# A change to a kernel

A Trainium2 kernel in raw Bass for eight cores. Each change is traced through the code before it is run; then its result is given, and at the end why.

## The inputs

From the reference program:

~~~python
D_MODEL = 2048
BATCH = 16
SEQ = 2048
DEPTH = 1
PLE_DIM = 256
GLA_HEADS = 4
GLA_DK = D_MODEL // 16
GLA_DV = D_MODEL // 8
GLA_RANK = 16
GLA_TAU = 16.0
GLA_CHUNK = 64
SWA_Q_HEADS = 16
SWA_KV_HEADS = 4
SWA_HEAD_DIM = D_MODEL // 32
WINDOW = 128
D_FF = 4 * D_MODEL
EPS = 1e-6
NEG = -1e30
BRANCH_A_WIDTH = GLA_HEADS * GLA_DV
BRANCH_B_WIDTH = SWA_Q_HEADS * SWA_HEAD_DIM
SPLIT_SIZES = [
    GLA_HEADS * GLA_DK,
    GLA_HEADS * GLA_DK,
    GLA_HEADS * GLA_DV,
    GLA_HEADS * GLA_DV,
    GLA_RANK,
    SWA_Q_HEADS * SWA_HEAD_DIM,
    SWA_KV_HEADS * SWA_HEAD_DIM,
    SWA_KV_HEADS * SWA_HEAD_DIM,
    D_MODEL,
    D_MODEL,
]
IN_WIDTH = sum(SPLIT_SIZES)
SPLITS = [int(s) for s in np.cumsum(SPLIT_SIZES)[:-1]]
kernel_name = "hybrid_gla_swa_sink_alibi_block"
def setup_inputs(seed: int = 0) -> dict:
    key = jax.random.key(seed)
    ks = jax.random.split(key, 20)
    f32 = jnp.float32
    def nrm(k, shape, scale):
        return jax.random.normal(k, shape, f32) * scale
    def gain(k, shape):
        return 1.0 + 0.05 * jax.random.normal(k, shape, f32)
    return {
        "x": nrm(ks[0], (BATCH, SEQ, D_MODEL), 1.0),
        "p": nrm(ks[1], (DEPTH, BATCH, SEQ, PLE_DIM), 1.0),
        "norm_mix": gain(ks[2], (DEPTH, D_MODEL)),
        "w_in": nrm(ks[3], (DEPTH, D_MODEL, IN_WIDTH), D_MODEL ** -0.5),
        "w_decay": nrm(ks[4], (DEPTH, GLA_RANK, GLA_HEADS * GLA_DK), GLA_RANK ** -0.5),
        "b_decay": nrm(ks[5], (DEPTH, GLA_HEADS * GLA_DK), 0.1),
        "gla_norm": gain(ks[6], (DEPTH, GLA_DV)),
        "attn_sinks": nrm(ks[7], (DEPTH, SWA_Q_HEADS), 0.5),
        "w_branch_a": nrm(ks[8], (DEPTH, BRANCH_A_WIDTH, D_MODEL), BRANCH_A_WIDTH ** -0.5),
        "w_branch_b": nrm(ks[9], (DEPTH, BRANCH_B_WIDTH, D_MODEL), BRANCH_B_WIDTH ** -0.5),
        "w_out": nrm(ks[10], (DEPTH, D_MODEL, D_MODEL), D_MODEL ** -0.5),
        "norm_mlp": gain(ks[11], (DEPTH, D_MODEL)),
        "w_up": nrm(ks[12], (DEPTH, D_MODEL, D_FF), D_MODEL ** -0.5),
        "w_down": nrm(ks[13], (DEPTH, D_FF, D_MODEL), D_FF ** -0.5),
        "norm_ple": gain(ks[14], (DEPTH, D_MODEL)),
        "w_ple_gate": nrm(ks[15], (DEPTH, D_MODEL, D_MODEL), D_MODEL ** -0.5),
        "w_ple_proj": nrm(ks[16], (DEPTH, PLE_DIM, D_MODEL), PLE_DIM ** -0.5),
        "norm_final": gain(ks[17], (D_MODEL,)),
    }
~~~

## The kernel

This version passes the check below. Parts that the changes do not touch are left out, as marked.

~~~python
import numpy as np
import concourse.bass as bass
import concourse.mybir as mybir
from concourse.bass_utils import run_bass_kernel_spmd
from collections import namedtuple
F32 = mybir.dt.float32
I32 = mybir.dt.int32
BF16 = mybir.dt.bfloat16
AF = mybir.ActivationFunctionType
ALU = mybir.AluOpType
AX = mybir.AxisListType
D = 2048
T = 512
EPS = 1e-6
N_CORES = 8
SLOPES = [2.0 ** (-8.0 * (h + 1) / 16.0) for h in range(16)]
C_GAIN, C_SINK, C_GN, C_TRI, C_DIST, C_ID, C_END = 0, 64, 80, 336, 464, 720, 848
A_QT, A_KT, A_VT, A_G2 = 0, 4096, 8192, 16384
A_YAT, A_YBT = 24576, 32768
A_PB0, A_PTB0, A_T = 40960, 45056, 49152
A_ACT, A_ASUM, A_XB = 0, 16384, 36864
A_Y, A_Z, A_US = 55296, 59392, 63488
A_ACT1, A_H0, A_R0 = 16384, 32768, 65536
A_X1, A_X1B = 40960, 24576
A_END = 67584
PIECE = 1024
NSTG = 4
SLAB = 4608
SLAB7 = 7168
PAIR_SLAB = 9216
PIECE7 = 1792
RING1 = 26880
RING0 = RING1 - NSTG * PIECE * 2
CONV_SHARE = (0.04, 0.2, 0.38, 0.38)
NLD = 8
W_OF = {2: 0, 5: 256, 6: 512, 7: 768, 1: 1024, 3: 1280, 4: 1536}
Step = namedtuple("Step", "kind t a banks tmp slab first last n")
class Values:
    def __init__(self, nc, counted):
        self.nc = nc
        self.counted = counted
        self.value = {}
        self.count = {}
        self.sems = {}
    def sem(self, name):
        if name not in self.sems:
            self.sems[name] = self.nc.alloc_semaphore(name)
        return self.sems[name]
    def up(self, name, *keys, by=1):
        self.count[name] = self.count.get(name, 0) + by
        for k in keys:
            assert k not in self.value, k
            self.value[k] = (name, self.count[name])
        return self.sem(name), by
    def at(self, *key):
        if self.counted is None:
            return self.sem("pe_dense"), 1
        name, n = self.counted[key]
        return self.sem(name), n
def slab_plan():
    plan = []
    def simple(name, w, c0, kc=16, ncols=256, r0=0):
        plan.append((name, [(w, r0, kc, c0, ncols, 0, ncols)]))
# ... lines 64 to 97 left out
def slab_len(pcs):
    return max(off - off % rl + kc * rl for (_, _, kc, _, _, off, rl) in pcs)
def is_mlp(name):
    return name[:2] in ("up", "dn")
# ... lines 102 to 114 left out
def quadrants(base):
    return ((base, 1, 0), (base + 256, 0, 0), (base + 512, 1, 1), (base + 768, 0, 1))
# ... lines 117 to 134 left out
def cast_engine(name, p):
    if is_mlp(name):
        return ("pool", "act", "pool", "act")[p]
    if name[:2] in ("wo", "pg"):
        return ("pool", "act", "pool", "act", "act")[p]
    return ("pool", "pool", "act", "pool", "pool")[p]
def sum_engine(p):
    return ("dve", "pool", "dve", "dve")[p]
class Order:
    def __init__(self, nt, tps):
# ... lines 145 to 151 left out
        self.seven = [mlp[i] and i // self.ns > 1 for i in range(nt * self.ns)]
        self.pair = [mlp[i] and i // self.ns == 1 for i in range(nt * self.ns)]
        self.lens = [PAIR_SLAB if self.pair[i] else SLAB7 if self.seven[i] else slab_len(self.plan[i % self.ns][1])
                     for i in range(nt * self.ns)]
        self.staged = [i // self.ns <= self.conv[i % self.ns] for i in range(nt * self.ns)]
        self.wb = [i // self.ns == self.conv[i % self.ns] and i // self.ns + 1 < nt for i in range(nt * self.ns)]
        self.items = []
        self.sp_items = []
# ... lines 160 to 179 left out
    def put(self, time, kind, t, *a, d=0, ab=0, tmp=0, slab=None, first=False, last=False):
        self.items.append((time, (kind, t, a, d, ab, tmp, slab, first, last)))
    def sp(self, time, kind, *a):
        self.sp_items.append((time, (kind,) + a))
    def is7(self, t, name):
        return self.seven[t * self.ns + self.sid[name]]
    def squares(self, s):
        kind, a = s.kind, s.a
# ... lines 188 to 200 left out
    def square_order(self):
        self.turn, turns = {}, []
        for s in self.steps:
            for which, k in self.squares(s):
                if k > 0:
                    n = len(turns)
                    self.turn[s.t, which, k] = (n % 2, turns[n - 2] if n >= 2 else None)
                    turns.append((s.t, which, k))
    def first_use(self):
        seen = set()
        self.opens = set()
        for s in self.steps:
            if s.kind in ("up", "dn", "ub", "db"):
                q = 0 if s.kind in ("up", "ub") else s.a[0]
                k = (s.kind, s.t, q)
                if k not in seen:
                    seen.add(k)
                    self.opens.add((s.kind, s.t) + s.a)
    def group(self, kind, t, *a, dur=3.46, slab=None, of=None, first=False, last=False, ab=0, tmp=0):
        i = None if slab is None else (t if of is None else of) * self.ns + self.sid[slab]
        if first:
            self.slab_start[i] = self.clock
        self.clock += dur
        self.put(self.clock, kind, t, *a, d=1, ab=ab, tmp=tmp, slab=i, first=first, last=last)
        return self.clock
    def mixer(self, t):
        t0 = self.clock
        put = self.put
# ... lines 229 to 328 left out
        put = self.put
# ... lines 330 to 344 left out
        put = self.put
# ... lines 346 to 358 left out
                put(e + (2.6 if j < 7 else 1.6), "um", t, q, j)
                put(e + 3.15, "asum", t, q, j)
            if q == 3:
                d0 = self.clock
            for j in range(8):
                b, e = self.block("db", t, q, j, slab="dn%d_%d" % (q, j))
                put(b + 1.8, "dy", t, q, j)
                put(b + 3.6, "dz", t, q, j)
                put(e + 0.1, "dx", t, q, j)
        if nxt:
            n = t + 1
            for i in range(2):
                self.sp(m0 + 4.0 + i, "xb", n, i)
                self.sp(m0 + 64.0 + 16.0 * i, "xb", n, 2 + i)
                self.sp(d0 + 32.0 + 20.0 * i, "xb", n, 4 + i)
            for k in range(8):
                put(m0 + 30.0 + 5.0 * k, "nsq", n, k)
                put(m0 + 100.0 + 5.0 * k, "nsq", n, 8 + k)
            put(m0 + 159.0, "rms", n, "mix", ab=1)
            for k in range(8):
                put(d0 + 3.0 + 4.0 * k, "na", n, 8 + k)
                put(d0 + 66.0 + 4.0 * k, "na", n, k)
    def gated(self, t):
        put = self.put
        p0 = self.clock
        put(p0 + 7.81, "rms", t, "ple", ab=1)
        for j in range(8):
            for c in range(2):
                f = 2 * j + c
                e = self.group("pg", t, f, dur=3.9, slab="pg%d" % j, first=c == 0, last=c == 1, ab=1, tmp=1)
                put(max(e + 0.02, p0 + 7.82 + 0.01 * f), "pge", t, f)
        put(self.clock + 0.1, "pgl", t)
    def pair_gated(self):
        put = self.put
        p0 = self.clock
        put(p0 + 3.91, "rms", 0, "ple", ab=1)
        put(p0 + 11.6, "rms", 1, "ple", ab=1)
        for n in range(4):
            self.sp(p0 + 1.0 + 8.0 * n, "xb", 2, n)
        for k in range(16):
            put(p0 + 22.0 + 4.2 * k, "nsq", 2, k)
        put(p0 + 95.0, "rms", 2, "mix", ab=1)
        for n in range(18):
            if n == 8:
                n0 = self.clock
            for t in range(2):
                j = n - 2 * t
                for c in range(2):
                    if 0 <= j < 8:
                        e = self.group("pg", t, 2 * j + c, dur=3.9, slab="pg%d" % j, of=1, first=c + t == 0,
                                       last=c + t == 2, ab=1, tmp=1)
                        put(e + 0.02, "pge", t, 2 * j + c)
            if n == 7:
                e0 = self.clock
                put(e0 - 7.7, "pgl", 0)
                put(e0 + 10.0, "rms", 0, "fin", ab=1)
        put(self.clock + 0.1, "pgl", 1)
        for n, k in enumerate((8, 9, 10, 11, 12, 13, 14, 15, 0, 1, 2, 3, 4, 5, 6, 7)):
            put(n0 + 1.0 + 0.85 * n, "na", 2, k)
    def block(self, kind, t, *a, slab, tmp=0):
        i = t * self.ns + self.sid[slab]
        self.slab_start[i] = b = self.clock
        self.clock += 6.13
        self.put(b + 0.01, kind, t, *a, d=4, tmp=tmp, slab=i, first=True, last=True)
        return b, self.clock
    def tail(self):
        t = self.nt - 1
        self.put(self.end + 1.0, "rms", t, "fin", ab=1)
        for n, k in enumerate((8, 9, 10, 11, 12, 13, 14, 15, 0, 1, 2, 3, 4, 5, 6, 7)):
            self.put(self.end + 2.0 + n, "fn", t, k)
        for n, g in enumerate((2, 3, 0, 1)):
            self.sp(self.end + 100.0 + n, "out", t, g)
    def loads(self):
        self.piece = {}
        self.pieces = []
        self.uses = sorted(self.slab_start, key=lambda i: self.slab_start[i])
        for i in self.uses:
            t, s = divmod(i, self.ns)
            start = self.slab_start[i]
            if self.staged[i]:
                ln = 4 * PIECE if self.pair[i] else self.lens[i]
                for p in range((ln + PIECE - 1) // PIECE):
                    self.piece[i, p] = len(self.pieces)
                    self.pieces.append((i, p))
                    self.sp(start - 24.0 + 0.1 * p, "stg", i, p)
                    if self.pair[i]:
                        self.put(start - 9.0 + 1.7 * p, "wsum", t, i, p, sum_engine(p))
                    else:
                        self.put(start - 9.0 + 1.7 * p, "cast", t, i, p, cast_engine(self.names[s], p))
                if self.wb[i]:
                    self.sp(start + (2.0 if self.pair[i] else -3.0), "wb", i)
            else:
                self.sp(start - 20.5, "ld", i)
        self.n_pieces = [sum((i, p) in self.piece for p in range(5)) for i in range(self.nt * self.ns)]
    def ring(self):
        self.off, self.over, self.stage_before, self.over_stage = {}, {}, {}, {}
        pos, live, pieces, known = 0, [], [], set()
        for n, i in enumerate(self.uses):
            for p in range(5 if self.staged[i] else 0):
                if (i, p) in self.piece:
                    b = self.piece[i, p] % NSTG
                    c = RING0 + 2 * PIECE * b
                    self.over_stage[i, p] = [x[0] for x in live if x[1] < c + 2 * PIECE and x[2] > c
                                             and (x[0], b) not in known]
                    known.update((j, b) for j in self.over_stage[i, p])
                    pieces.append((i, p))
            lent = not any(self.staged[x] for x in self.uses[n:n + 5])
            cap = RING1 if lent else RING0
            ln = self.lens[i]
            if pos + ln > cap:
                pos = 0
            hit = [x for x in live if x[1] < pos + ln and x[2] > pos]
            live = [x for x in live if x not in hit] + [(i, pos, pos + ln)]
            self.off[i] = pos
            self.over[i] = [x[0] for x in hit]
            self.stage_before[i] = pieces[-NSTG:] if pos + ln > RING0 else []
            pos += ln
    def number(self):
        nd = na = nf = nb = 0
        out = []
        held = {}
        of = {"uy": "ub", "uz": "ub", "uw": "ub", "ux": "ub", "uc": "ub", "um": "ub", "dy": "db", "dz": "db", "dx": "db",
              "upe": "up", "pge": "pg"}
        for _, (kind, t, a, d, ab, tmp, slab, first, last) in self.items:
            if kind in of:
                banks, f, n = held[of[kind], t, a]
                out.append(Step(kind, t, a, banks, f, None, False, False, n))
                continue
            banks, f, n = [], [], None
            if kind in ("ub", "db"):
                n = nb
                nb += 1
                if n % 2:
                    d, ab = 0, 4
            for _ in range(d):
                banks.append((nd % 4, nd // 4))
                nd += 1
            for _ in range(ab):
                banks.append((4 + na % 4, na // 4))
                na += 1
            for _ in range(tmp):
                f.append((nf % 4, nf // 4))
                nf += 1
            held[kind, t, a] = (banks, f, n)
            out.append(Step(kind, t, a, banks, f, slab, first, last, n))
        return out
def evac_engine(kind, n):
    if kind in ("q", "k"):
        return "act" if n % 2 == 0 else "dve"
    if kind == "v":
        return "dve" if n % 4 == 3 else "act"
    if kind == "sq":
        return "act" if n % 2 == 0 else "dve"
    return {"gz": "act", "sk": "act", "sv": "dve"}[kind]
def emit(nc, counted, n_seq, seq_len):
    NT = n_seq * seq_len // T
    TPS = seq_len // T
    order = Order(NT, TPS)
    NS = order.ns
    V = Values(nc, counted)
    up, at = V.up, V.at
    last_t = NT - 1
    x_d = nc.dram_tensor("x", [NT, 128, 16, T], F32, kind="ExternalInput").ap()
    p_d = nc.dram_tensor("p", [NT, 128, 2, T], F32, kind="ExternalInput").ap()
    cst_d = nc.dram_tensor("cst", [128, C_END], F32, kind="ExternalInput").ap()
    wdx_d = nc.dram_tensor("wdx", [17, 512], F32, kind="ExternalInput").ap()
    wgz_f = nc.dram_tensor("wgz_f", [128, 256], F32, kind="ExternalInput").ap()
    wf = nc.dram_tensor("wf", [NS, 128, SLAB], F32, kind="ExternalInput").ap()
    out_d = nc.dram_tensor("out", [NT, 128, 16, T], F32, kind="ExternalOutput").ap()
    wsc = nc.dram_tensor("wsc", [NS, 128, SLAB7], BF16).ap()
    h_d = nc.dram_tensor("h_parked", [128, 16, T], F32).ap()
    A = nc.alloc_sbuf_tensor
    hT = A("hT", [128, 16, T], F32)
    U = [A("u%d" % i, [128, 16, T], BF16) for i in range(2)]
    ring = A("ring", [128, RING1], BF16)
    cst = A("cst_sb", [128, C_END], F32)
    smask = A("smask", [128, T], BF16)
    identb = A("identb", [128, 128], BF16)
    onesb = A("onesb", [128, 128], BF16)
    wdec = A("wdec", [32, 512], BF16)
    wgz = A("wgz", [128, 16, 16], BF16)
# ... lines 540 to 552 left out
    banks = [nc.alloc_psum_tensor("bank%d" % i, [128, 512], F32) for i in range(8)]
    def view(base, off, nbytes, dt, pat=None, **kw):
        flat = base[:] if len(base.shape) == 2 else base[:].rearrange("p a b -> p (a b)")
        if base.dtype != BF16:
            flat = flat.bitcast(BF16)
        a = flat[:, off // 2:(off + nbytes) // 2]
        if dt != BF16:
            a = a.bitcast(dt)
        if pat:
            a = a.rearrange(pat, **kw)
        return a
    def av(off, nbytes, dt, pat=None, **kw):
        return view(arena, off, nbytes, dt, pat, **kw)
    AB = "p (a b) -> p a b"
# ... lines 567 to 606 left out
    def bcast(ap, n):
        return bass.AP(ap.tensor, ap.offset, [list(ap.ap[0]), [0, n]] + [list(d) for d in ap.ap[1:]])
    def gain(n, k):
        return gains[:, 16 * n + k:16 * n + k + 1]
    def slab(i):
        return ring[:, order.off[i]:order.off[i] + order.lens[i]]
    def slab3(i, kc, n):
        return slab(i)[:, 0:kc * n].rearrange("p (k c) -> p k c", k=kc)
    def span(i, p):
        return PIECE * p, min(PIECE * (p + 1), 4 * PIECE if order.pair[i] else order.lens[i])
    def weights7(i, m, kk):
        c = PIECE7 * (kk // 2) + W_OF[m] + 128 * (kk % 2)
        return slab(i)[:, c:c + 128]
    def weights_plain(i, c, k):
        p, o = k // 4, 128 * (k // 2 % 2)
        if c == k % 2:
            o += PIECE7 * p + W_OF[3 if c == 0 else 4]
        else:
            o += SLAB7 + 512 * p + (0 if c else 256)
        return slab(i)[:, o:o + 128]
    def u_sums(t):
        return view(U[1 - t % 2], 0, 16384, BF16, AB, a=8), us1
    def act_sums():
        return asum[:, :, 0:1024], asum[:, :, 1024:1280]
    def moving(nat, sums, m, kk):
        ab, corner = sums
        if m == 1:
            return corner[:, kk, :]
        if m == 2:
            return nat[:, 2 * kk, 0:256]
        if m == 5:
            return nat[:, 2 * kk + 1, 256:512]
        return ab[:, kk, 256 * {4: 0, 3: 1, 6: 2, 7: 3}[m]:256 * {4: 0, 3: 1, 6: 2, 7: 3}[m] + 256]
    def corners(pair):
        ap = pair.rearrange("p a b -> p (a b)")
        return bass.AP(ap.tensor, ap.offset, [list(ap.ap[0]), [768, 2], [1, 256]])
    def middle(pair):
        return pair.rearrange("p a b -> p (a b)")[:, 256:768]
    def quads(ap, o, step):
        return bass.AP(ap.tensor, ap.offset + o, [list(ap.ap[0]), [step, 2], [1, 256]])
    def twice(ap):
        return bass.AP(ap.tensor, ap.offset, [list(ap.ap[0]), [0, 2], [1, 256]])
    def two(ap):
        return ap.rearrange("p (a b) -> p a b", a=2)
    def resid(t):
        return h0 if t == 0 else hT
    def next_x(t, k):
        if t == 1:
            return x1[0][:, k, :] if k < 12 else x1[1][:, k - 12, :]
        return x2[:, k, :] if t == 2 else xb[:, k % 8, :]
    def per_layer(t):
        return svx[:, 0:4, :].rearrange("p a b -> p (a b)").rearrange("p (k c) -> p k c", k=2) if t == 1 else pT[:]
    def rstd_of(t, which):
        if (t, which) in ((0, "mlp"), (1, "ple")):
            return r0
        return rB[:, 0 if which == "mix" else 1, :]
    def sum_of(t, which):
        if (t, which) in ((1, "ple"), (2, "mix")):
            return rB[:, 0, :]
        return fin1 if (t, which) == (1, "fin") else acc[:]
    def before(t, which):
        early = {(1, "mix"): None, (0, "mlp"): (1, "mix"), (1, "mlp"): (0, "mlp"), (0, "ple"): (1, "mlp"),
                 (1, "ple"): (0, "ple"), (2, "mix"): (1, "ple"), (0, "fin"): (2, "mix"), (1, "fin"): (0, "fin")}
        if (t, which) in early:
            return early[t, which]
        if which == "mlp":
            return (t - 1, "fin")
        if which == "mix":
            return (t - 1, "mlp")
        if which == "ple":
            return (t + 1, "mix") if t < last_t else (t, "mlp")
        return (t, "ple")
    def stored(t, g):
        return ("park", g) if t == 1 else ("out", t - 1, g)
    def tok(m):
        return slice(m * 128, (m + 1) * 128)
    def key0(t, m):
        return 128 if t % TPS == 0 and m == 0 else 0
    def sq_scratch(t):
        return sqTs[1 - t % 2], (zz0s[1 - t % 2], zz1)
    def pe_program(pe):
        def open_bank(b):
            if b[1] > 0:
                pe.wait_ge(*at("bank", b[0], b[1] - 1))
            return banks[b[0]]
        def open_slab(s):
            i = s.slab
            if not s.first:
                return
            if order.staged[i]:
                for p in range(order.n_pieces[i]):
                    pe.wait_ge(*at("cast1" if order.pair[i] else "cast", i, p))
            else:
                pe.wait_ge(*at("ld", i))
        def keys_of(s, *more):
            return more + ((("slab", s.slab),) if s.last else ())
        def dense(s, lhs, rhs, kc, n_out=128, arrives=None):
            pb = open_bank(s.banks[0])
            open_slab(s)
            for k in range(kc):
                if arrives is not None:
                    arrives(k)
                ins = pe.matmul(pb[0:n_out, :], lhsT=lhs(k), rhs=rhs(k), start=(k == 0), stop=(k == kc - 1))
            ins.then_inc(*up("pe_dense", *keys_of(s, ("mm", s.kind, s.t) + s.a)))
        def dense_tok(s, u, m0):
            pb = open_bank(s.banks[0])
            open_slab(s)
            w = slab3(s.slab, 16, 256)
            for half in range(2):
                for k in range(16):
                    ins = pe.matmul(pb[:, 256 * half:256 * half + 256], lhsT=u[:, k, tok(m0 + half)], rhs=w[:, k, :],
                                    start=(k == 0), stop=(k == 15))
            ins.then_inc(*up("pe_dense", *keys_of(s, ("mm", s.kind, s.t) + s.a)))
        def seven(s, nat, sums, arrives):
            X, Z, W, R = [banks[b[0]] for b in s.banks]
# ... lines 722 to 726 left out
            def product(m, kks):
                for kk in kks:
                    if kk == 0 and m in opens:
                        open_bank(s.banks[opens[m]])
                    ins = pe.matmul(place[m], lhsT=weights7(s.slab, m, kk), rhs=moving(nat, sums, m, kk),
                                    start=(kk == 0 and m in opens), stop=(kk == 7 and m in (3, 2, 1, 6)))
                return ins
# ... lines 734 to 756 left out
                def arrives(k, n=a[0]):
                    if kind == "q" and n == 0:
                        pe.wait_ge(*at("na", t, k))
# ... lines 760 to 783 left out
                def arrives(k, n=a[0]):
                    if n == 0:
                        pe.wait_ge(*at("mg", t, k))
# ... lines 787 to 789 left out
                def arrives(k):
                    if opens:
                        pe.wait_ge(*at("u1", t, k))
                dense(s, lambda k: weights_plain(s.slab, a[1] % 2, k), lambda k: u[:, k, :], 16, arrives=arrives)
            elif kind == "ub":
                def arrives(kk):
                    pe.wait_ge(*at("usum", t, kk))
# ... lines 797 to 799 left out
                def arrives(k, q=a[0]):
                    if opens:
                        pe.wait_ge(*at("act", t, q, k))
# ... lines 803 to 805 left out
                def arrives(kk, q=a[0]):
                    pe.wait_ge(*at("asum", t, q, kk))
# ... lines 808 to 930 left out
                        ins = pe.matmul(py[:, 64 * jj:64 * jj + 64], lhsT=PTb[kvp][:, 2 * jj + hh, :],
                                        rhs=svx[:, m + hh, 64 * kv:64 * kv + 64], start=(n == 0),
                                        stop=(n == len(halves) - 1))
                ins.then_inc(*up("pe_swa", ("spv", t, un)))
            elif kind == "sytr":
                m = a[0]
                ptb = open_bank(s.banks[0])[:, :].bitcast(BF16)
                pe.wait_ge(*at("ybn", t, 2 * m))
                pe.wait_ge(*at("ybn", t, 2 * m + 1))
                for c in range(8):
                    ins = pe.transpose(ptb[:, 128 * c:128 * c + 128], ybn[m % 2][:, 128 * c:128 * c + 128], identb[:])
                ins.then_inc(*up("pe_swa", ("sytr", t, m)))
    def act_program(act):
        def square(t, which, k):
            if k == 0:
                if (t, which) == (1, "ple"):
                    act.wait_ge(*at("na", 1, 7))
                elif (t, which) == (0, "fin"):
                    act.wait_ge(*at("acc", 0, "ple", 15))
                elif (t, which) == (1, "fin"):
                    act.wait_ge(*at("go_done", 1))
                elif (t, which) == (2, "mlp"):
                    act.wait_ge(*at("acc", 0, "fin", 15))
                elif before(t, which) is not None:
                    act.wait_ge(*at("acc", *before(t, which), 15))
                dst = sum_of(t, which)
            else:
                buf, old = order.turn[t, which, k]
                if old is not None:
                    act.wait_ge(*at("acc", *old))
                dst = sqf[:, buf, :]
            src = next_x(t, k) if which == "mix" else hT[:, k, :] if which == "mlp" else resid(t)[:, k, :]
            act.activation(out=dst, in_=src, func=AF.Square).then_inc(*up("act_square", ("sq2", t, which, k)))
        for k in range(16):
            if k % 4 == 0:
                act.wait_ge(*at("x0", k // 4))
            if k >= 3:
                act.wait_ge(*at("sq0mm", k - 3))
            act.activation(out=fA[:, 1 + k % 3, :].bitcast(BF16)[:, 0:T], in_=hT[:, k, :],
                           func=AF.Square).then_inc(*up("act_square", ("sq0", k)))
        act.wait_ge(*at("sq0mm", 15))
        act.activation(out=rB[:, 0, :], in_=banks[7][:, :], func=AF.Ln, bias=EPS, scale=1.0 / D).then_inc(
            *up("act_norm", ("ln0",)))
        act.wait_ge(*at("ln0"))
        act.activation(out=rB[:, 0, :], in_=rB[:, 0, :], func=AF.Exp, scale=-0.5).then_inc(
            *up("act_norm", ("rstd", 0, "mix")))
        for s in order.steps:
            kind, t, a = s.kind, s.t, s.a
            if kind == "start" and t == 2:
                act.wait_ge(*at("acc", 1, "fin", 15))
                act.wait_ge(*at("sst", 1, 3))
                act.activation(out=Sbf[:], in_=Sst[:], func=AF.Copy).then_inc(*up("act_gla", ("sbf2",)))
            elif kind in ("q", "k", "sq", "sk", "gz") and evac_engine(kind, a[0] if a else 0) == "act":
                pb = banks[s.banks[0][0]]
                act.wait_ge(*at("mm", kind, t, *a))
                if kind == "sk":
                    if t % TPS and a[0] == 0:
                        act.wait_ge(*at("kv_moved", t))
                    dst, src = skx[:, a[0], 128:640], pb[:, :]
                elif kind == "gz":
                    dst, src = gzx[0:16, :], pb[0:16, :]
                else:
                    dst, src = {"q": qT, "k": kT, "sq": sq_scratch(t)[0]}[kind][:, a[0], :], pb[:, :]
                act.activation(out=dst, in_=src, func=AF.Copy).then_inc(
                    *up("act_proj", ("bank",) + s.banks[0], (kind, t) + a))
            elif kind == "v" and evac_engine("v", 2 * a[0] + a[1]) == "act":
                j, mp = a
                act.wait_ge(*at("mm", "v", t, j, mp))
                act.activation(out=vt[:, 2 * mp:2 * mp + 2, 256 * j:256 * j + 256],
                               in_=banks[s.banks[0][0]][:, :].rearrange("p (a b) -> p a b", a=2),
                               func=AF.Copy).then_inc(*up("act_proj", ("bank",) + s.banks[0], ("v", t, j, mp)))
            elif kind in ("r", "gate"):
                act.wait_ge(*at("mm", kind, t, *a))
                if s.tmp[0][1] > 0:
                    act.wait_ge(*at("tmp", s.tmp[0][0], s.tmp[0][1] - 1))
                keys = [("th", kind, t) + a]
                if kind == "gate":
                    keys.append(("bank",) + s.banks[0])
                act.activation(out=fA[:, s.tmp[0][0], :], in_=banks[s.banks[0][0]][:, :], func=AF.Tanh,
                               scale=0.5).then_inc(*up("act_gate", *keys))
            elif kind == "cast" and a[2] == "act":
                i, p = a[0], a[1]
                q0, q1 = span(i, p)
                act.wait_ge(*at("stg", i, p))
                for j in order.over[i]:
                    act.wait_ge(*at("slab", j))
                    if order.wb[j]:
                        act.wait_ge(*at("wb", j))
                act.activation(out=slab(i)[:, q0:q1], in_=stg[order.piece[i, p] % NSTG][:, 0:q1 - q0],
                               func=AF.Copy).then_inc(*up("act_cast", ("cast", i, p)))
            elif kind == "wsum":
                i, p = a[0], a[1]
                act.wait_ge(*at("stg", i, p))
                for j in order.over[i]:
                    act.wait_ge(*at("slab", j))
                    if order.wb[j]:
                        act.wait_ge(*at("wb", j))
                o, o2 = PIECE7 * p + W_OF[3], SLAB7 + 512 * p
                src = stg[order.piece[i, p] % NSTG]
                act.activation(out=slab(i)[:, o:o + 512], in_=src[:, 256:768], func=AF.Copy)
                act.activation(out=two(slab(i)[:, o2:o2 + 512]), in_=quads(src, 0, 768), func=AF.Copy).then_inc(
                    *up("act_cast", ("cast1", i, p)))
            elif kind == "wo":
                act.wait_ge(*at("h1", t, a[0]))
                square(t, "mlp", a[0])
            elif kind == "upe":
                q, k = a
                act.wait_ge(*at("upf", t, q, k))
                act.activation(out=act_pair[t][:, k, :], in_=fA[:, s.tmp[0][0], :], func=AF.Square).then_inc(
                    *up("act_mlp", ("act", t, q, k), ("tmp",) + s.tmp[0]))
            elif kind in ("uy", "dy"):
                if s.n >= 2:
                    act.wait_ge(*at("ys_read", s.n - 2))
                act.wait_ge(*at("y", s.n))
                keys = [("ys", s.n)] + ([("bank",) + s.banks[0]] if kind == "uy" else [])
                act.activation(out=ysb[s.n % 2][:], in_=banks[s.banks[0][0]][:, :], func=AF.Copy).then_inc(
                    *up("act_seven", *keys))
            elif kind == "uz":
                if ("zs_read", s.n - 2) in order.zs_reads:
                    act.wait_ge(*at("zs_read", s.n - 2))
                act.wait_ge(*at("z", s.n))
                act.activation(out=zsb[s.n % 2][:], in_=banks[s.banks[1][0]][:, :], func=AF.Copy).then_inc(
                    *up("act_seven", ("bank",) + s.banks[1], ("zs", s.n)))
            elif kind == "uc":
                q, j = a
                act.wait_ge(*at("f2", s.n))
                act.activation(out=corners(actb[:, 2 * j:2 * j + 2, :]), in_=two(fA[:, s.tmp[0][0], :]),
                               func=AF.Square).then_inc(*up("act_mlp", ("tmp",) + s.tmp[0], ("actc", t, q, j)))
            elif kind == "um":
                q, j = a
                act.wait_ge(*at("f1", s.n))
                act.activation(out=middle(actb[:, 2 * j:2 * j + 2, :]), in_=fA[:, s.tmp[1][0], :], func=AF.Square).then_inc(
                    *up("act_mlp", ("tmp",) + s.tmp[1], ("act7", t, q, j)))
            elif kind == "dn" and a[0] == 3:
                act.wait_ge(*at("u2", t, a[1]))
                square(t, "ple", a[1])
            elif kind == "dx" and a[0] == 3:
                for f in (2 * a[1], 2 * a[1] + 1):
                    act.wait_ge(*at("u2", t, f))
                    square(t, "ple", f)
            elif kind == "nsq":
                k = a[0]
                if k % 4 == 0:
                    act.wait_ge(*at("xb", t, k // 4))
                square(t, "mix", k)
            elif kind == "rms":
                which = a[0]
                r = rstd_of(t, which)
                act.wait_ge(*at("rms", t, which))
                if which == "mix":
                    act.wait_ge(*at("na", t - 1, 7))
                elif which == "mlp":
                    if t > 1:
                        act.wait_ge(*at("fn", t - 1, 7))
                elif which == "ple":
                    if t == 0:
                        act.wait_ge(*at("upf", 1, 3, 15))
                    elif t == 1:
                        act.wait_ge(*at("upf", 0, 3, 15))
                    else:
                        act.wait_ge(*at("f1", order.blk["ub", t, 3, 7]))
                else:
                    act.wait_ge(*at("pgz", t, 15))
                    if t == 0:
                        act.wait_ge(*at("pgz", 0, 15))
                    elif t == 1:
                        act.wait_ge(*at("fn", 0, 7))
                act.activation(out=r, in_=banks[s.banks[0][0]][:, :], func=AF.Ln, bias=EPS, scale=1.0 / D).then_inc(
                    *up("act_norm", ("bank",) + s.banks[0], ("rln", t, which)))
                act.wait_ge(*at("rln", t, which))
                act.activation(out=r, in_=r, func=AF.Exp, scale=-0.5).then_inc(*up("act_norm", ("rstd", t, which)))
            elif kind == "pge":
                act.wait_ge(*at("pgz", t, a[0]))
                z = fA[:, s.tmp[0][0], :]
                act.activation(out=z, in_=z, func=AF.Tanh, scale=0.5).then_inc(*up("act_gate", ("pgt", t, a[0])))
                for which, k in order.squares(s):
                    act.wait_ge(*at("h3", t, k))
                    square(t, which, k)
            elif kind == "pgl":
                act.wait_ge(*at("h3", t, 15))
                square(t, "fin", 15)
# ... lines 1112 to 1194 left out
    def dve_program(dve):
        def small(key, wait=None):
            return up("dve_gla", key)
# ... lines 1198 to 1211 left out
        dve.wait_ge(*at("const"))
        def add_halves(pair, ab, corner, key):
            flat = pair.rearrange("p a b -> p (a b)")
            dve.tensor_tensor(out=ab[:, 0:256], in0=flat[:, 512:768], in1=flat[:, 0:256], op=ALU.subtract)
            dve.tensor_tensor(out=ab[:, 256:512], in0=flat[:, 256:512], in1=flat[:, 768:1024], op=ALU.subtract)
            dve.tensor_tensor(out=two(ab[:, 512:1024]), in0=pair[:, :, 0:256], in1=pair[:, :, 256:512], op=ALU.add)
            dve.tensor_tensor(out=corner, in0=flat[:, 0:256], in1=flat[:, 768:1024], op=ALU.add).then_inc(
                *up("dve_sums", key))
        def finish_pg(t, f, tmp, pp):
            z = fA[:, tmp[0], :]
            dve.wait_ge(*at("pgt", t, f))
            dve.wait_ge(*at("mm", "pp", t, f))
            dve.scalar_tensor_tensor(out=z, in0=z, scalar=1.0, in1=banks[pp[0]][:, :], op0=ALU.add,
                                     op1=ALU.mult).then_inc(*up("dve_pg", ("bank",) + pp, ("pgm", t, f)))
            dve.wait_ge(*at("pgm", t, f))
            h = resid(t)[:, f, :]
            dve.scalar_tensor_tensor(out=h, in0=z, scalar=0.5, in1=h, op0=ALU.mult,
                                     op1=ALU.add).then_inc(*up("dve_pg", ("h3", t, f), ("tmp",) + tmp))
        held = None
        for s in order.steps:
# ... lines 1232 to 1279 left out
            elif kind == "wsum" and a[2] == "dve":
# ... lines 1281 to 1283 left out
                for j in order.over[i]:
                    dve.wait_ge(*at("slab", j))
                    if order.wb[j]:
                        dve.wait_ge(*at("wb", j))
                dve.tensor_tensor(out=dst[:, 0:512], in0=src[:, 0:512], in1=src[:, 512:1024], op=ALU.add)
                dve.tensor_tensor(out=two(dst[:, 512:1024]), in0=quads(src, 0, 768), in1=two(src[:, 256:768]),
                                  op=ALU.subtract)
                dve.tensor_tensor(out=dst[:, 1024:1280], in0=src[:, 256:512], in1=src[:, 512:768],
                                  op=ALU.add).then_inc(*up("dve_cast", ("cast", i, p)))
            elif kind == "bra":
                br, j, c = a
# ... lines 1295 to 1381 left out
            elif kind == "dz":
                q, j = a
                pair = hT[:, 2 * j:2 * j + 2, :]
                X, Z, W = [banks[b[0]] for b in s.banks[0:3]]
                if q > 0:
                    dve.wait_ge(*at("h2p", t, q - 1, j))
                    dve.wait_ge(*at("h2d", t, q - 1, j))
                dve.wait_ge(*at("z", s.n))
                dve.tensor_tensor(out=middle(pair), in0=Z[:, :], in1=middle(pair), op=ALU.add).then_inc(
                    *up("dve_seven", ("dz", s.n)))
                dve.tensor_tensor(out=corners(pair), in0=corners(pair), in1=two(Z[:, :]), op=ALU.subtract).then_inc(
                    *up("dve_seven", ("bank",) + s.banks[1], ("dzc", s.n)))
                dve.wait_ge(*at("ys", s.n))
                dve.wait_ge(*at("dzc", s.n))
                dve.tensor_tensor(out=corners(pair), in0=two(X[:, :]), in1=corners(pair), op=ALU.add).then_inc(
                    *up("dve_seven", ("bank",) + s.banks[0], ("dy", s.n)))
                dve.wait_ge(*at("w", s.n))
                dve.wait_ge(*at("dy", s.n))
                dve.tensor_tensor(out=corners(pair), in0=twice(W[:, 0:256]), in1=corners(pair), op=ALU.add).then_inc(
                    *up("dve_seven", ("bank",) + s.banks[2], ("dw", s.n)))
            elif kind == "dx":
                q, j = a
                pair = hT[:, 2 * j:2 * j + 2, :]
                dve.wait_ge(*at("x", s.n))
                dve.wait_ge(*at("dw", s.n))
                dve.tensor_tensor(out=corners(pair), in0=two(banks[s.banks[3][0]][:, :]), in1=corners(pair),
                                  op=ALU.add).then_inc(*up("dve_seven", ("bank",) + s.banks[3], ("h2d", t, q, j)))
                if q == 3:
# ... lines 1410 to 1601 left out
    def pool_program(pool):
        pool.dma_start(out=wgz[:], in_=wgz_f.rearrange("p (kc c) -> p kc c", kc=16), max_dma_last_dim=8192).then_inc(
            *up("wgz_load", ("wgz",), by=16))
        def add(t, which, k):
            pool.wait_ge(*at("sq2", t, which, k))
            if k >= 2:
                pool.wait_ge(*at("acc", t, which, k - 1))
            else:
                pool.wait_ge(*at("sq2", t, which, 0))
            if k == 15 and before(t, which) is not None:
                pool.wait_ge(*at("rms", *before(t, which)))
            total = sum_of(t, which)
            pool.tensor_tensor(out=accb[:] if k == 15 else total, in0=total, in1=sqf[:, order.turn[t, which, k][0], :],
                               op=ALU.add).then_inc(*up("pool_norm", ("acc", t, which, k)))
        for s in order.steps:
            kind, t, a = s.kind, s.t, s.a
            if kind == "pT":
                if t == 1:
                    pool.wait_ge(*at("spv", t, 7))
                elif t > 1:
                    pool.wait_ge(*at("mm", "pp", 0 if t == 2 else t - 1, 15))
                pool.dma_start(out=per_layer(t), in_=p_d[t], max_dma_last_dim=8192).then_inc(
                    *up("p_load%d" % (t % 2), ("pT", t), by=16))
            elif kind == "cast" and a[2] == "pool":
                i, p = a[0], a[1]
                q0, q1 = span(i, p)
                pool.wait_ge(*at("stg", i, p))
                for j in order.over[i]:
                    pool.wait_ge(*at("slab", j))
                    if order.wb[j]:
                        pool.wait_ge(*at("wb", j))
                pool.tensor_copy(out=slab(i)[:, q0:q1], in_=stg[order.piece[i, p] % NSTG][:, 0:q1 - q0]).then_inc(
                    *up("pool_cast", ("cast", i, p)))
            elif kind == "bra" and a[0] == 1:
                fi = 4 * a[1] + a[2]
                tmp = order.gate_tmp[t, 1, a[1], a[2]]
                pool.wait_ge(*at("gb", t, fi))
                pool.tensor_tensor(out=mgT[:, fi, :], in0=fA[:, tmp[0], :], in1=hT[:, fi, :], op=ALU.add).then_inc(
                    *up("pool_merge", ("mg", t, fi), ("tmp",) + tmp))
            elif kind == "wsum" and a[2] == "pool":
                i, p = a[0], a[1]
                src, dst = stg[order.piece[i, p] % NSTG], slab(i)[:, PIECE7 * p:PIECE7 * p + PIECE7]
                pool.wait_ge(*at("stg", i, p))
                for j in order.over[i]:
                    pool.wait_ge(*at("slab", j))
                    if order.wb[j]:
                        pool.wait_ge(*at("wb", j))
                pool.tensor_tensor(out=dst[:, 0:512], in0=src[:, 0:512], in1=src[:, 512:1024], op=ALU.add)
                pool.tensor_tensor(out=two(dst[:, 512:1024]), in0=quads(src, 0, 768), in1=two(src[:, 256:768]),
                                   op=ALU.subtract)
                pool.tensor_tensor(out=dst[:, 1024:1280], in0=src[:, 256:512], in1=src[:, 512:768],
                                   op=ALU.add).then_inc(*up("pool_cast", ("cast", i, p)))
            elif kind == "uz":
                t2, t1 = fA[:, s.tmp[0][0], :], fA[:, s.tmp[1][0], :]
                y, z = ysb[s.n % 2], zsb[s.n % 2]
                if s.tmp[0][1] > 0:
                    pool.wait_ge(*at("tmp", s.tmp[0][0], s.tmp[0][1] - 1))
                if s.tmp[1][1] > 0:
                    pool.wait_ge(*at("tmp", s.tmp[1][0], s.tmp[1][1] - 1))
                pool.wait_ge(*at("ys", s.n))
                pool.wait_ge(*at("zs", s.n))
                pool.tensor_tensor(out=t2, in0=y[:], in1=z[:], op=ALU.subtract).then_inc(
                    *up("pool_seven", ("ut2", s.n)))
                pool.tensor_tensor(out=t1[:, 0:256], in0=y[:, 256:512], in1=z[:, 0:256], op=ALU.add)
                pool.tensor_tensor(out=t1[:, 256:512], in0=y[:, 0:256], in1=z[:, 256:512], op=ALU.add).then_inc(
                    *up("pool_seven", ("ut", s.n), ("ys_read", s.n), ("zs_read", s.n)))
            elif kind == "dz":
                q, j = a
                mid, y = middle(hT[:, 2 * j:2 * j + 2, :]), ysb[s.n % 2]
                pool.wait_ge(*at("ys", s.n))
                pool.wait_ge(*at("dz", s.n))
                pool.tensor_tensor(out=mid[:, 0:256], in0=mid[:, 0:256], in1=y[:, 256:512], op=ALU.add)
                pool.tensor_tensor(out=mid[:, 256:512], in0=mid[:, 256:512], in1=y[:, 0:256], op=ALU.add).then_inc(
                    *up("pool_seven", ("ys_read", s.n), ("h2p", t, q, j)))
            for which, k in order.squares(s):
                if k > 0:
                    add(t, which, k)
    def sp_program(sp):
        sp.dma_start(out=cst[:], in_=cst_d[:, :]).then_inc(*up("c_load", ("cld",), by=16))
        for g in range(4):
            sp.dma_start(out=hT[:, 4 * g:4 * g + 4, :], in_=x_d[0][:, 4 * g:4 * g + 4, :]).then_inc(
                *up("x_load%d" % g, ("x0", g), by=16))
        sp.dma_start(out=fA[0:17, 0, :], in_=wdx_d[:, :]).then_inc(*up("wd_load", ("cld2",), by=16))
        for e in order.sp_steps:
            kind, a = e[0], e[1:]
            if kind == "stg":
                i, p = a
                n = order.piece[i, p]
                q0, q1 = span(i, p)
                if n >= NSTG:
                    sp.wait_ge(*at("cast", *order.pieces[n - NSTG]))
                    if order.pair[order.pieces[n - NSTG][0]]:
                        sp.wait_ge(*at("cast1", *order.pieces[n - NSTG]))
                for j in order.over_stage[i, p]:
                    sp.wait_ge(*at("slab", j))
                sp.dma_start(out=stg[n % NSTG][:, 0:q1 - q0], in_=wf[i % NS][:, q0:q1]).then_inc(
                    *up("stage%d" % (n % NSTG), ("stg", i, p), by=16))
            elif kind == "wb":
                i = a[0]
                for p in range(order.n_pieces[i]):
                    sp.wait_ge(*at("cast", i, p))
                    if order.pair[i]:
                        sp.wait_ge(*at("cast1", i, p))
                ln = SLAB7 if order.pair[i] else order.lens[i]
                sp.dma_start(out=wsc[i % NS][:, 0:ln], in_=slab(i)[:, 0:ln]).then_inc(
                    *up("write_back%d" % (i % 4), ("wb", i), by=16))
            elif kind == "ld":
                i = a[0]
                s = i % NS
                for j in order.over[i]:
                    sp.wait_ge(*at("slab", j))
                    if order.wb[j]:
                        sp.wait_ge(*at("wb", j))
                for ip in order.stage_before[i]:
                    sp.wait_ge(*at("cast", *ip))
                    if order.pair[ip[0]]:
                        sp.wait_ge(*at("cast1", *ip))
                sp.wait_ge(*at("wb", order.conv[s] * NS + s))
                sp.dma_start(out=slab(i), in_=wsc[s][:, 0:order.lens[i]]).then_inc(
                    *up("ring%d" % (i % NLD), ("ld", i), by=16))
            elif kind == "x":
                t, g = a
                sp.wait_ge(*at("mg", t, 4 * g + 3))
                sp.dma_start(out=hT[:, 4 * g:4 * g + 4, :], in_=x_d[t][:, 4 * g:4 * g + 4, :]).then_inc(
                    *up("x_load%d" % g, ("x", t, g), by=16))
            elif kind == "xb":
                t, n = a
                c = (0, 4, 8, 12, 0, 4)[n]
                if t == 1:
                    if n < 3:
                        sp.wait_ge(*at("ybT", 0, 3))
                    else:
                        sp.wait_ge(*at("mm", "bra", 0, 0, 3, 3))
                elif t == 2:
                    sp.wait_ge(*at("mm", "dn", n // 2, 3, 15))
                elif n < 2:
                    sp.wait_ge(*at("mm", "bra", t - 1, 1, 3, 3))
                elif n < 4:
                    sp.wait_ge(*at("sq2", t, "mix", 4 * (n - 2) + 3))
                else:
                    sp.wait_ge(*at("na", t, 4 * (n - 2) + 3))
                if t == 1:
                    dst = x1[0][:, c:c + 4, :] if n < 3 else x1[1]
                else:
                    dst = x2[:, c:c + 4, :] if t == 2 else xb[:, 4 * (n % 2):4 * (n % 2) + 4, :]
                sp.dma_start(out=dst, in_=x_d[t][:, c:c + 4, :]).then_inc(
                    *up("next_load%d" % (n % 4), ("xb", t, n), by=16))
            elif kind == "park":
                g = a[0]
                sp.wait_ge(*at("h1", 0, 4 * g + 3))
                sp.dma_start(out=h_d[:, 4 * g:4 * g + 4, :], in_=hT[:, 4 * g:4 * g + 4, :]).then_inc(
                    *up("park_store%d" % g, ("park", g), by=16))
            elif kind == "h0":
                g = a[0]
                sp.wait_ge(*at("park", g))
                sp.wait_ge(*at("mm", "bra", 1, 1, 3, 3))
                sp.dma_start(out=h0[:, 4 * g:4 * g + 4, :], in_=h_d[:, 4 * g:4 * g + 4, :]).then_inc(
                    *up("park_load%d" % g, ("h0", g), by=16))
            elif kind == "out":
                t, g = a
                sp.wait_ge(*at("fn", t, 4 * g + 3))
                sp.dma_start(out=out_d[t][:, 4 * g:4 * g + 4, :], in_=resid(t)[:, 4 * g:4 * g + 4, :]).then_inc(
                    *up("out_store%d" % g, ("out", t, g), by=16))
        for g in range(4):
            sp.wait_ge(*at("out", last_t, g))
    order.gate_tmp = {(s.t,) + s.a: s.tmp[0] for s in order.steps if s.kind == "gate"}
    order.blk = {(s.kind, s.t) + s.a: s.n for s in order.steps if s.kind in ("ub", "db")}
    order.zs_reads = {("zs_read", s.n) for s in order.steps if s.kind == "ub"}
    order.go_banks = {(s.t, s.a[0]): s.banks for s in order.steps if s.kind == "go"}
    with nc.Block() as block:
        @block.sync
        def _(g):
            sp_program(g)
        @block.gpsimd
        def _(g):
            pool_program(g)
        @block.tensor
        def _(g):
            pe_program(g)
        @block.scalar
        def _(g):
            act_program(g)
        @block.vector
        def _(g):
            dve_program(g)
    return V.value
def build(n_seq=2, seq_len=2048):
    counted = emit(bass.Bass("TRN2", target_bir_lowering=False, dynamic_dma_scratch_size=1024), None, n_seq, seq_len)
    nc = bass.Bass("TRN2", target_bir_lowering=False, dynamic_dma_scratch_size=1024)
    emit(nc, counted, n_seq, seq_len)
    return nc
def make_consts(norm_mix, norm_mlp, norm_ple, norm_final, attn_sinks, gla_norm):
    c = np.zeros((128, C_END), np.float32)
    for n, g in enumerate((norm_mix, norm_mlp, norm_ple, norm_final)):
        c[:, C_GAIN + 16 * n:C_GAIN + 16 * (n + 1)] = np.asarray(g, np.float32).reshape(16, 128).T
    c[:, C_SINK:C_SINK + 16] = np.asarray(attn_sinks, np.float32).reshape(1, 16)
# ... lines 1798 to 1807 left out
def to_tiles(a):
    n, d = a.shape
    return np.ascontiguousarray(a.reshape(n // T, T, d // 128, 128).transpose(0, 3, 2, 1))
def from_tiles(a):
    nt, _, kc, _ = a.shape
    return a.transpose(0, 3, 2, 1).reshape(nt * T, kc * 128)
_NC_CACHE = {}
def kernel(x, p, norm_mix, w_in, w_decay, b_decay, gla_norm, attn_sinks, w_branch_a, w_branch_b,
           w_out, norm_mlp, w_up, w_down, norm_ple, w_ple_gate, w_ple_proj, norm_final):
    x = np.asarray(x, np.float32)
    B, SEQ, _ = x.shape
# ... lines 1819 to 1850 left out
~~~

## The check

Each version is built for the chip and then run in the instruction-level simulator with its race detector on. The run must end, and the outputs must be finite and agree with the reference within bounds. A version can fail by a data race, a semaphore race, a deadlock, NaN or inf, wrong values, a read of memory that it has not written, or a refusal by the build. The simulator fills memory that was never written with NaN and refuses most reads of bytes that still belong to an earlier tile.

## Change 1, to the kernel above

~~~diff
--- before.py
+++ after.py
@@ -446,7 +446,7 @@
                     else:
                         self.put(start - 9.0 + 1.7 * p, "cast", t, i, p, cast_engine(self.names[s], p))
                 if self.wb[i]:
-                    self.sp(start + (2.0 if self.pair[i] else -3.0), "wb", i)
+                    self.put(start + (2.0 if self.pair[i] else -1.5), "wb", t, i)
             else:
                 self.sp(start - 20.5, "ld", i)
         self.n_pieces = [sum((i, p) in self.piece for p in range(5)) for i in range(self.nt * self.ns)]
@@ -1018,6 +1018,15 @@
                         act.wait_ge(*at("wb", j))
                 act.activation(out=slab(i)[:, q0:q1], in_=stg[order.piece[i, p] % NSTG][:, 0:q1 - q0],
                                func=AF.Copy).then_inc(*up("act_cast", ("cast", i, p)))
+            elif kind == "wb":
+                i = a[0]
+                for p in range(order.n_pieces[i]):
+                    act.wait_ge(*at("cast", i, p))
+                    if order.pair[i]:
+                        act.wait_ge(*at("cast1", i, p))
+                ln = SLAB7 if order.pair[i] else order.lens[i]
+                act.dma_start(out=wsc[i % NS][:, 0:ln], in_=slab(i)[:, 0:ln]).then_inc(
+                    *up("write_back%d" % (i % 4), ("wb", i), by=16))
             elif kind == "wsum":
                 i, p = a[0], a[1]
                 act.wait_ge(*at("stg", i, p))
@@ -1696,15 +1705,6 @@
                     sp.wait_ge(*at("slab", j))
                 sp.dma_start(out=stg[n % NSTG][:, 0:q1 - q0], in_=wf[i % NS][:, q0:q1]).then_inc(
                     *up("stage%d" % (n % NSTG), ("stg", i, p), by=16))
-            elif kind == "wb":
-                i = a[0]
-                for p in range(order.n_pieces[i]):
-                    sp.wait_ge(*at("cast", i, p))
-                    if order.pair[i]:
-                        sp.wait_ge(*at("cast1", i, p))
-                ln = SLAB7 if order.pair[i] else order.lens[i]
-                sp.dma_start(out=wsc[i % NS][:, 0:ln], in_=slab(i)[:, 0:ln]).then_inc(
-                    *up("write_back%d" % (i % 4), ("wb", i), by=16))
             elif kind == "ld":
                 i = a[0]
                 s = i % NS
~~~

### Trace

1. The diff, hunk by hunk.
 - `loads`: the write-back leaves the SP list (`self.sp(..., "wb", i)`) and becomes a compute step, `self.put(..., "wb", t, i)`. The non-pair offset goes from -3.0 to -1.5; the pair offset stays +2.0.
 - `act_program`: a new `wb` branch waits on `cast` and `cast1`, then issues `act.dma_start` from `slab(i)` to `wsc`, raising `write_back%d` by 16.
 - `sp_program`: the same branch is deleted.

2. Shape of the new step. `put` gives `d=0, ab=0, tmp=0, slab=None`. In `number`, "wb" is not in `of`, so it takes no bank or tmp and becomes a Step with `a=(i,)`. Bank numbering is unchanged, and `i = a[0]` matches. The key `("wb", i)` is raised once, so the assertion in `up` holds. `squares`, the sort and part of the PE and DVE dispatch are left out; "cast" steps already pass through them the same way.

3. Legality. A DMA issued from ACT is HWDGE according to the Trainium skill, with SBUF source and DRAM destination. There is no cast, since both sides are BF16. The partition dim is 128, and the length is at most 7168 elements.

4. Can ACT wait for its own later cast? Casts sit at `start - 9.0 + 1.7 * p`. A slab of 4608 has 5 pieces, so p=4 is at -2.2. The wb is at -1.5, after it. The old -3.0 would have preceded p=4, which `pg` gives to "act". Pair slabs have 4 pieces, the last at -3.9, with wb at +2.0. Closed by those offsets.

5. Can an ACT cast of slab i wait on `at("wb", j)` that ACT issues later? This requires start_i - 9 + 1.7p to lie before start_j - 1.5.
 - RING0 = 26880 - 8192 = 18688. Slabs of 4096 to 4608 fit four times and a fifth wraps, so j is about four uses back. At two groups of 3.46 per slab that is roughly 27 against a need of about 7.5.
 - A pair slab of 9216 could hit an immediate predecessor of 4096 only if it wraps just after a slab at 8192, that is, after three slots mod four. Two equal mixers of uniform slabs give an even count.
 - With pos 8192 the first pair takes 8192..17408, and the second wraps to 0..9216, overlapping the first. Each pair slab serves two tiles, so the distance should be about four groups, 13.8. The cast is then at start_j + 4.8, after wb at +2.0.
 The plan and `pair_mlp` are left out, so the exact counts remain unseen; no printed line gives the bad order.

6. Cycle through Pool or DVE? The wb on ACT waits for Pool and DVE casts earlier in the same `order.steps`. Those wait on `stg`, on `slab` j and on an earlier `wb`. ACT's own casts or `wsum` copies of the same slab already wait on that `slab` j and that `wb` earlier in ACT's program. The wait order remains backward, so no cycle is found.

7. Cycle through SP? `ld` at start_x - 20.5 waits for wb j. ACT ahead of wb j needs `stg` pieces, whose SP time is 15 before the cast; these are far ahead of that `ld`. The `nsq` steps need `xb`, issued tens of units earlier (64 against 100). Removing SP's waits on `cast` only lets SP run ahead; `stg` keeps its own `cast` and `cast1` waits, and `ld` keeps `stage_before`.

8. Data order. Before the DMA reads `slab(i)`, ACT waits on every `cast`, its own included, and on `cast1` for pairs. Rewriters of those ring bytes wait on `wb` j in every cast, `wsum` and `ld` whose slab has j in its `over` list. Is `over_stage` missing that wait? It covers staging against slabs above RING0, and the cap is RING1 only when `uses[n:n+5]`, n itself included, holds nothing staged; such slabs have no wb. The `ld` from `wsc` waits on `at("wb", order.conv[s] * NS + s)`, a full count of 16 per write, so leaving one queue loses no order.

9. Semaphores. `write_back%d` is keyed by i % 4. Two writes on one name are at least four slabs apart; with four slots, for slabs of 4096 to 4608, the cast of i+4 waits on wb i before wb i+4 can issue, and with the two slots of pair slabs a cast in between already waits on it. One issuer, now ACT, issues the writes of all four names in program order, and the wb order among slabs keeps the same pattern. This closes as far as the printed ring code goes.

10. Weighing. The riskiest new access is ACT's DMA placed behind ACT's own casts; -1.5 against -2.2 closes it, and ring distance covers step 5. The remaining doubt is a deadlock at a transition in the unseen plan. The forecast is a pass.

Verdict before the run: it passes the check (chance of passing: 82 in 100).

### Result

The version passed the check. It also gave the right result on a Trainium2 chip.

## Why change 1 passed

A near version deadlocked:

~~~text
DeadlockException: Deadlock detected!
simulate(): machine quiescent with 5 timeline(s) still parked — deadlock:
  Core 0: ACT waits for an instruction of its own.
  Core 0: ACT is stuck at I-68193 (EventSemaphore, just before kernel.py:1028): act_cast (Sem111) is 372 and must be >= 373. ACT I-68198 (Activation, kernel.py:1019) would add 1, but comes 5 instructions after this wait, on the same engine; 87 more instructions would add to it.
[cut]
~~~

From that version to this one:

~~~diff
--- before.py
+++ after.py
@@ -447,5 +447,5 @@
                         self.put(start - 9.0 + 1.7 * p, "cast", t, i, p, cast_engine(self.names[s], p))
                 if self.wb[i]:
-                    self.put(start + (2.0 if self.pair[i] else -3.0), "wb", t, i)
+                    self.put(start + (2.0 if self.pair[i] else -1.5), "wb", t, i)
             else:
                 self.sp(start - 20.5, "ld", i)
~~~

The change moves each write-back from SP to ACT, and its branch makes ACT wait for all casts of slab i, including casts that ACT itself issues. The rule comes from the code and the message: an engine runs its program in order, so an ACT wait for an ACT increment must stand after the instruction that raises it.

Casts sit at `start - 9.0 + 1.7 * p`. For `p = 4` that is start - 2.2, and `cast_engine` gives "act" to piece 4 of "pg" slabs: `("pool", "act", "pool", "act", "act")[p]`. The passing line puts the write-back at -1.5, after every cast. Pair slabs have four pieces, the last at -3.9, and their write-back stays at +2.0.

The near version differs only in -3.0, which lies between piece 3 (-3.9) and piece 4 (-2.2). Its message fits: ACT needs `act_cast` 373, has 372, and the Activation that would add 1 comes 5 instructions later on the same engine. That the waited piece is `p = 4` of such a slab is likely; the message names no slab.

In the kernel before the change the same -3.0 was harmless because SP held the wait, and ACT could go on to its cast.

The trace in hindsight. The forecast was right. Step 4 decided it: it placed the fifth piece at -2.2, the write-back at -1.5, and noted that -3.0 would have come before an ACT cast. The recount agrees.

Step 8 holds where it says "such slabs have no wb": only a slab placed under the RING1 cap can reach the bytes above RING0 that `over_stage` tests, that cap needs the slab itself to be unstaged, and `self.wb` is set only for slabs that are staged.

Steps 2 and 5 rested partly on left-out lines: the plan, `squares` and `pair_mlp`. Step 5's ring distances were estimates, and the pass settles that no such cycle occurs in the checked build.

To carry over. When a DMA with its waits moves onto an engine that also produces some of the awaited counts, compare its place in that engine's order with the last such producer, piece by piece.
